# A change to a kernel

A Trainium2 kernel in raw Bass. Each change is traced through the code before it is run; then its result is given, and at the end why.

## The inputs

From the reference program:

~~~python
D_MODEL = 1024
BATCH = 1
SEQ = 512
DEPTH = 1
DEC_BATCH = 8
DEC_SEQ = 1
PAST_LEN = 4096
PAGE_SIZE = 128
A_GROUPS = 4
A_GROUP_W = 128
A_WIDTH = A_GROUPS * A_GROUP_W
CHUNK = 128
B_HEADS = 8
B_HEAD_DIM = 64
B_WIDTH = B_HEADS * B_HEAD_DIM
MOBA_BLOCK = 256
MOBA_TOPK = 3
Q_CHUNK = 8
MIX_WIDTH = A_WIDTH + B_WIDTH
IN_WIDTH = 3 * A_WIDTH + 4 * B_WIDTH
SPLIT_AT = (A_WIDTH, 2 * A_WIDTH, 3 * A_WIDTH, 3 * A_WIDTH + B_WIDTH,
            3 * A_WIDTH + 2 * B_WIDTH, 3 * A_WIDTH + 3 * B_WIDTH)
EPS = 1e-6
NEG = -1e30
kernel_name = "hymba_sgu_moba_alibi_step"
_drawn_inputs = setup_inputs
def setup_inputs(seed: int = 0) -> dict:
    key = jax.random.key(seed)
    ks = jax.random.split(key, 16)
    n_pages = PAST_LEN // PAGE_SIZE
    n_used = DEC_BATCH * n_pages
    n_phys = (n_used * 5 + 3) // 4
    perm = jax.random.permutation(ks[0], n_phys)
    page_table = perm[:n_used].reshape(DEC_BATCH, n_pages).astype(jnp.int32)
    nrm = jax.random.normal
    return {
        "x_prompt": nrm(ks[1], (BATCH, SEQ, D_MODEL), jnp.float32),
        "x_sample": nrm(ks[2], (DEC_BATCH, DEC_SEQ, D_MODEL), jnp.float32),
        "cache_k": nrm(ks[3], (DEPTH, n_phys, PAGE_SIZE, B_HEADS, B_HEAD_DIM), jnp.float32),
        "cache_v": nrm(ks[4], (DEPTH, n_phys, PAGE_SIZE, B_HEADS, B_HEAD_DIM), jnp.float32),
        "page_table": page_table,
        "g_pre": 1.0 + 0.05 * nrm(ks[5], (DEPTH, D_MODEL), jnp.float32),
        "w_in": nrm(ks[6], (DEPTH, D_MODEL, IN_WIDTH), jnp.float32) * D_MODEL ** -0.5,
        "sgu_gain": 1.0 + 0.05 * nrm(ks[7], (DEPTH, A_GROUPS, A_GROUP_W), jnp.float32),
        "sgu_w": nrm(ks[8], (DEPTH, A_GROUPS, CHUNK, CHUNK), jnp.float32) * CHUNK ** -0.5,
        "sgu_b": 1.0 + 0.1 * nrm(ks[9], (DEPTH, A_GROUPS, CHUNK), jnp.float32),
        "g_branch_a": 1.0 + 0.05 * nrm(ks[10], (DEPTH, A_WIDTH), jnp.float32),
        "g_branch_b": 1.0 + 0.05 * nrm(ks[11], (DEPTH, B_WIDTH), jnp.float32),
        "w_out": nrm(ks[12], (DEPTH, MIX_WIDTH, D_MODEL), jnp.float32) * MIX_WIDTH ** -0.5,
        "g_post": 1.0 + 0.05 * nrm(ks[13], (DEPTH, D_MODEL), jnp.float32),
    }
def setup_inputs(seed=0):
    import zlib
    import numpy as np
    out = dict(_drawn_inputs(seed))
    spreads = {}
    factors = {}
    for name, (base, spread) in spreads.items():
        noise = np.random.default_rng([zlib.crc32(name.encode()), seed]).standard_normal(out[name].shape)
        drawn = base * np.exp(spread * noise) if base else spread * noise
        out[name] = __import__('jax').numpy.asarray(drawn.astype(out[name].dtype))
    for name, factor in factors.items():
        out[name] = (out[name] * factor).astype(out[name].dtype)
    return out
~~~

## The kernel

This version passes the check below. Parts that the changes do not touch are left out, as marked.

~~~python
import concourse.bass as bass
import concourse.mybir as mybir
from contextlib import ExitStack
F32 = mybir.dt.float32
BF16 = mybir.dt.bfloat16
I32 = mybir.dt.int32
U32 = mybir.dt.uint32
ALU = mybir.AluOpType
ACT = mybir.ActivationFunctionType
AX = mybir.AxisListType
P = 128
D = 1024
KC = D // P
SEQ = 512
NT = SEQ // P
B = 8
H, HD = 8, 64
W = 512
G = 4
PAST = 4096
PAGE = 128
NPAGE = PAST // PAGE
BLK = 256
NB = PAST // BLK
TOP = 3
SQUARED = {"pj": ("va", "ga", "gb"), "spj": ("va", "ga")}
ROWS = PAGE // 2
EPS = 1e-6
SCALE = HD ** -0.5
NEG = -1e30
RING = 2048
SLOPES = [2.0 ** -(h + 1) for h in range(H)]
CHUNKS = ["k", "q", "v", "u", "va", "ga", "gb"]
COL = {"u": 0, "va": 1, "ga": 2, "q": 3, "k": 4, "v": 5, "gb": 6}
SUMS = 6
PARTS = 4
SHARE = 8
AHEAD = 5
SLOTS = NB + 2
PAIRS = H // 2
LOAD_BEHIND = {2: 0, 3: 1, 4: 2, 5: 3, 6: 4, 7: 5, 8: 6}
HEAD = [2 * (x % 4) + x // 4 for x in range(H)]
BIG = 3.0e38
def v_queue(b, k):
    if b < B - 1:
        return "POOL" if k == TOP - 1 else "SP"
    return ("SP", "POOL", "ACT")[k]
def make_plan():
    pairs = [(p, i) for p in range(PAIRS) for i in range(NT)]
    last = QUARTERS - 1
    lanes, spans, needs, rank = {}, {}, {}, {}
    def lane(eng, name, priority):
        lanes[eng, name] = []
        rank[eng, name] = priority
    def add(eng, name, s, lasts, *deps):
        lanes[eng, name].append(s)
        spans[eng, s] = lasts
        needs[eng, s] = deps
    for eng, names in (("PE", "gate score first turned attention side sample project"), ("ACT", "square score exp turn sample side evacuate fetch"),
                       ("DVE", "first " + DVE_LANES), ("POOL", POOL_LANES), ("SP", "weights spread rows residual fetch gather"),
                       ("Q", "value key weight")):
        for i, name in enumerate(names.split()):
            lane(eng, name, i)
    def project(s, lasts, *deps):
        add("PE", "project", s, lasts, *deps)
    def spj(c):
        name = CHUNKS[c]
        weights = [("Q", ("w", c))] if c else [("Q", ("w0", x)) for x in range(QUARTERS)]
        add("PE", "sample", ("spj", c), 1.9, *weights, *([] if c else [("DVE", ("xs",)), ("PE", ("rs",))]))
        extra = {"k": [("DVE", ("rs",))], "ga": [("DVE", ("spj", 4)), ("SP", ("vns",))],
                 "gb": [("DVE", ("spj", 1)), ("SP", ("krow", NT))]}.get(name, [])
        add("ACT", "sample", ("spj", c), {"va": 0.8, "ga": 0.8}.get(name, 0.35), ("PE", ("spj", c)), *extra)
        if name == "k":
            add("SP", "rows", ("krow", NT), 2.0, ("ACT", ("spj", c)))
        if name == "q":
            add("DVE", "sample", ("spj", c), 0.9, ("ACT", ("spj", c)))
            add("SP", "spread", ("qst",), 2.0, ("ACT", ("spj", c)))
            add("SP", "spread", ("qb", 0), 4.0, ("SP", ("qst",)))
        if name == "v":
            add("SP", "rows", ("vrow", NT), 2.0, ("ACT", ("spj", c)))
        if name == "va":
            add("POOL", "tiny", ("spj", c), 0.9, ("ACT", ("spj", c)))
            add("DVE", "sample", ("spj", c), 1.1, ("POOL", ("spj", c)))
            add("SP", "rows", ("vns",), 2.0, ("DVE", ("spj", c)))
        if name == "ga":
            add("PE", "sample", ("ra",), 0.3, ("ACT", ("spj", c)))
            add("DVE", "sample", ("ra",), 0.2, ("PE", ("ra",)))
            add("POOL", "tiny", ("spj", c), 0.9, ("DVE", ("ra",)))
            add("DVE", "sample", ("spj", c), 0.4, ("POOL", ("spj", c)))
    def kt(t):
        add("PE", "side", ("kt", t), 0.5, ("ACT", ("pj", 0, t)))
        add("ACT", "side", ("kt", t), 0.6, ("PE", ("kt", t)))
    def sg(t):
        add("PE", "side", ("sg", t), 1.4, ("DVE", ("pj", 4, t)))
        add("DVE", "groups", ("sg", t), 1.3, ("PE", ("sg", t)))
    for t in range(NT):
# ... lines 97 to 100 left out
        if t == 0:
            add("ACT", "square", ("xs",), 1.3, ("Q", ("xs",)))
            add("POOL", "root", ("xs",), 1.4, ("ACT", ("xs",)))
            add("PE", "first", ("xs",), 0.5, ("Q", ("xs",)))
            add("DVE", "first", ("xs",), 0.3, ("PE", ("xs",)))
            add("PE", "first", ("rs",), 0.3, ("POOL", ("xs",)))
            add("DVE", "first", ("rs",), 0.2, ("PE", ("rs",)))
    for c in range(len(CHUNKS)):
        spj(c)
        name = CHUNKS[c]
# ... lines 111 to 166 left out
    def turn_y(t):
        for half in range(2):
            project(("yt", t, half), 0.5, ("DVE", ("pj", 6, t)))
            add("DVE", "out", ("yt", t, half), 0.7, ("PE", ("yt", t, half)))
    def out(t, half):
        for x in range(QUARTERS):
            s = ("op", t, half) if x == last else ("op0", t, half, x)
            project(s, TILE_US / QUARTERS, *([("DVE", ("yt", t, 1)), ("Q", ("w", 7 + half))] if x == 0 else []))
        add("ACT", "evacuate", ("op", t, half), 0.8, ("PE", ("op", t, half)))
        add("DVE", "out", ("op", t, half), 0.8, ("ACT", ("op", t, half)), ("SP", ("res",)))
        if half == 1:
            add("POOL", "root", ("op", t, 1), 1.0, ("DVE", ("op", t, 1)))
            add("DVE", "scale", ("opf", t), 1.3, ("POOL", ("op", t, 1)))
            add("SP", "rows", ("yrow", t), 0.5, ("DVE", ("opf", t)))
    for t in range(NT):
# ... lines 182 to 210 left out
                deps = [("PE", ("ptr",) + pairs[a - 1] + (hh,))] if a >= 1 else []
                add("DVE", "attention", s + (hh,), 0.3 + 0.14 * (i + 1), ("PE", s), *deps)
                add("ACT", "exp", s + (hh,), 0.5 + 0.11 * (i + 1), ("DVE", s + (hh,)))
    add("SP", "residual", ("res",), 2.5, ("PE", ("pv", PAIRS - 1, NT - 1)), ("SP", ("vrow", NT)))
    for b in range(B):
        for n in range(NB):
            last_read = (NB * b + n - SLOTS) // NB
# ... lines 218 to 259 left out
        for hh in range(2):
# ... lines 261 to 269 left out
        for hh in range(2):
# ... lines 271 to 282 left out
    for half in range(2):
# ... lines 284 to 290 left out
    for half in range(2):
# ... lines 292 to 342 left out
        _, x, s, start = best
        eng = x[0]
# ... lines 345 to 360 left out
    left = {x: line[heads[x]] for x, line in lanes.items() if heads[x] < len(line)}
    assert not left, left
    return plan
PLAN_START = {"PE": 3.6, "ACT": 2.8, "DVE": 1.0, "POOL": 6.3, "SP": 18.0, "Q": 12.0}
LANDED = [(("x", 0), 4.3), (("x", 1), 10.5), (("x", 2), 12.5), (("x", 3), 14.5), (("xs",), 5.5), (("w", 1), 24.0),
          (("w0", 0), 5.8), (("w0", 1), 7.2), (("w0", 2), 8.6), (("w0", 3), 10.0)]
TILE_US, KEY_US, VALUE_US, LAG, MARGIN, SLACK, QUARTERS = 7.2, 1.65, 1.8, 0.25, 0.3, 0.05, 4
DVE_LANES = "attention groups norm out scale gate sample score tail"
POOL_LANES = "extract root tiny load fetch"
def hymba_kernel(nc, x_prompt, x_sample, cache_k, cache_v, page_table, g_pre, w_in, sgu_gain, sgu_w,
                 sgu_b, g_branch_a, g_branch_b, w_out, g_post,
                 y_prompt, y_sample, k_prompt, v_prompt, k_sample, v_sample, sgu_v_sample):
    PLAN = make_plan()
    ORDER = PLAN
    pa_use, sb_use = {}, {}
# ... lines 376 to 380 left out
            sb_use[s + (1,)] = len(sb_use)
        if s[0] in ("xs", "rr", "spj", "wt", "kt", "sg", "ptr", "turn", "yt", "fina", "fopa", "fin2", "fop"):
            sb_use[s] = len(sb_use)
    n_phys = cache_k.shape[1]
    k_rows = cache_k.rearrange("l g (p r) h d -> (l g p) (r h d)", r=2)
    v_pages = cache_v.rearrange("l g (p r) h d -> (l g) p r (h d)", r=2)
    x_rows = x_prompt.rearrange("b (t p) d -> (b t) p d", p=P)
# ... lines 388 to 390 left out
    y_rows = y_prompt.rearrange("b (t p) d -> (b t) p d", p=P)
# ... lines 392 to 399 left out
    q_rows = nc.dram_tensor("q_rows", [B, W], F32, kind="Internal").ap()
    ctx = ExitStack()
    with ctx:
        def sb(name, shape, dt=F32):
            return ctx.enter_context(nc.sbuf_tensor(name, shape, dt))
        def pb(name):
            return ctx.enter_context(nc.psum_tensor(name, [P, 512], F32))
        def sem(name):
            return ctx.enter_context(nc.semaphore(name))
        K = sb("K", [P, SLOTS, 2, W])
# ... lines 410 to 417 left out
        V = sb("V", [P, H * TOP, 2, HD])
        ksum = sb("ksum", [P, SUMS, W])
        win = sb("win", [P, 64])
        g128 = sb("g128", [P, 32])
        gT = sb("gT", [P, 32])
        selw = sb("selw", [32, 32], I32)
        selT = sb("selT", [32, 2, 32], I32)
        selP = sb("selP", [32, 2, 32], I32)
        qb = sb("qb", [P, W])
# ... lines 427 to 430 left out
        junk = sb("junk", [P, W], BF16)
# ... lines 432 to 435 left out
        one = sb("one", [P, 1])
# ... lines 437 to 444 left out
        yas = sb("yas", [P, P])
        vns = sb("vns", [P, P])
        mix = sb("mix", [P, P])
        obs = sb("obs", [P, P + 2])
        xs2 = sb("xs2", [P, 2, P])
# ... lines 450 to 454 left out
        rs = sb("rs", [P, 2])
        group = sb("group", [P, G])
        qsc = sb("qsc", [P, PAIRS])
        msum = sb("msum", [P, 48])
        rstd = sb("rstd", [P, 48])
# ... lines 460 to 481 left out
        MT = sb("MT", [H, B])
# ... lines 483 to 497 left out
        PA = [pb("PA0"), pb("PA1")]
        SB = [pb("SB0"), pb("SB1"), pb("SB2")]
        PO = pb("PO")
        DC = pb("DC")
        GB = pb("GB")
# ... lines 503 to 509 left out
        s_slowz = sem("sample_tables_cleared")
# ... lines 511 to 514 left out
        s_k = [sem(f"k_block_loaded{n}") for n in range(NB)]
        s_v = [sem("v_rows_loaded0"), sem("v_rows_loaded1")]
        s_vp = [sem("v_rows_loaded_by_pool0"), sem("v_rows_loaded_by_pool1")]
        s_store = sem("stored")
# ... lines 519 to 521 left out
        s_ms = sem("mean_square_ready")
        s_mso = sem("mean_square_of_y_ready")
        s_rs = sem("rstd_ready")
        pa_full = [sem("pa_full0"), sem("pa_full1")]
        pa_free = [sem("pa_free0"), sem("pa_free1")]
# ... lines 527 to 532 left out
        s_sq = sem("out_squared")
# ... lines 534 to 551 left out
        s_psm = sem("decode_sum_ready")
        s_obs = [sem("decode_rows_gathered0"), sem("decode_rows_gathered1")]
        s_ones = sem("ones_made")
        s_w0 = [sem(f"first_weights_loaded{x}") for x in range(QUARTERS)]
        s_diag = sem("rstd_diagonal_ready")
        s_qst = sem("q_rows_stored")
        s_qb = sem("q_row_spread")
# ... lines 559 to 563 left out
        s_xres = sem("x_residual_loaded")
        s_yo = sem("y_tile_ready")
# ... lines 566 to 571 left out
        def ones(rows, cols):
            return one[0:rows, :].broadcast_to([rows, cols])
# ... lines 574 to 577 left out
        xres = [qT[:, 0:2, :], qT[:, 2:4, :], kT[:, 0:2, :], kT[:, 2:4, :]]
        pT_flat = pT[:, :, :, :].rearrange("p x j q -> p x (j q)")
        stage = [pr[:, :, :], pT_flat[:, :, :], v[:, 2:4, :], vn[:, :, :]]
# ... lines 581 to 589 left out
        def w_src(c):
            if c < len(CHUNKS):
                o = COL[CHUNKS[c]] * W
                return w_in_v[:, :, o:o + W]
            return w_out_v[:, :, (c - len(CHUNKS)) * W:(c - len(CHUNKS) + 1) * W]
        def w_wait(eng, c):
            if c == 0:
                for x in range(QUARTERS):
                    eng.wait_ge(s_w0[x], 16)
            elif c % 2 == 0:
                eng.wait_ge(s_w[0], 16 * (c // 2))
            else:
                eng.wait_ge(s_w[1], 16 * (c // 2 + 1))
        def pa_full_wait(eng, step):
            n = pa_use[step]
            eng.wait_ge(pa_full[n % 2], n // 2 + 1)
        def pa_evac_wait(eng, step):
            n = pa_use[step]
            eng.wait_ge(pa_free[n % 2], n // 2 + 1)
        def pa_begin(eng, step):
            n = pa_use[step]
            if n >= 2:
                eng.wait_ge(pa_free[n % 2], n // 2)
            return PA[n % 2]
        def sb_full_wait(eng, step):
            n = sb_use[step]
            eng.wait_ge(sb_full[n % 3], n // 3 + 1)
        def sb_evac_wait(eng, step):
            n = sb_use[step]
            eng.wait_ge(sb_free[n % 3], n // 3 + 1)
        def sb_begin(eng, step):
            n = sb_use[step]
            if n >= 3:
                eng.wait_ge(sb_free[n % 3], n // 3)
            return SB[n % 3]
        def sb_bank(step):
            return SB[sb_use[step] % 3]
        def sb_filled(ins, step):
            ins.then_inc(sb_full[sb_use[step] % 3], 1)
        def sb_emptied(ins, step):
            ins.then_inc(sb_free[sb_use[step] % 3], 1)
# ... lines 631 to 640 left out
        sq_use = {}
# ... lines 642 to 648 left out
        def fetch_v(eng, b, hh, k, j, name):
            regs = [eng.alloc_register(f"{name}{b}_{hh}_{k}_{j}_{i}") for i in range(4)]
            row = TOP + 2 * k + j
            eng.load(regs, selP[row:row + 1, b % 2, 4 * hh:4 * hh + 4])
            for i in range(4):
                page = eng.snap(regs[i], min_val=0, max_val=n_phys - 1)
                x = 4 * hh + i
                eng.dma_start(V[j * ROWS:(j + 1) * ROWS, x * TOP + k, :, :],
                              v_pages[bass.ds(page, 1), :, :, HEAD[x] * HD:(HEAD[x] + 1) * HD]
                              .rearrange("a p r d -> p (a r) d")).then_inc((s_vp if v_queue(b, k) == "POOL" else s_v)[hh], 16)
            for r in regs:
                eng.free_register(r)
        def sum_rows(eng, b, n):
            eng.wait_ge(s_k[n], 16 * (b + 1))
            if n < SUMS and b >= 1:
                eng.wait_ge(s_scr, b)
            if n in (4, 5) and b == 0:
                sb_full_wait(eng, ("xs",))
            if n >= SUMS:
                eng.wait_ge(s_gs, G * b + (n - SUMS) // 4 + 1)
            at = (NB * b + n) % SLOTS
            eng.tensor_tensor(ksum[:, n % SUMS, :], K[:, at, 0, :], K[:, at, 1, :], ALU.add).then_inc(s_dsum, 1)
        def multiply_selected(eng, b, which, name):
            rows = {}
            for x in which:
                rows.setdefault(x // H, []).append(x % H)
            for k, heads in rows.items():
                regs = [eng.alloc_register(f"blk{name}{b}_{k}_{x}") for x in heads]
                eng.load(regs, selT[k:k + 1, b % 2, heads[0]:heads[-1] + 1])
                for x, r in zip(heads, regs):
                    col = HEAD[x] * HD
                    n = eng.snap(r, min_val=0, max_val=SLOTS - 1)
                    last = eng.tensor_tensor(kq[:, x * TOP + k, :, :],
                                             K[:, bass.ds(n, 1), :, col:col + HD].rearrange("p a r d -> p (a r) d"),
                                             qb[:, col:col + HD].unsqueeze(1).broadcast_to([P, 2, HD]), ALU.mult)
                for r in regs:
                    eng.free_register(r)
            return last
        def wait_v(eng, b, hh):
            by_pool = sum(v_queue(x, k) == "POOL" for x in range(b + 1) for k in range(TOP))
            eng.wait_ge(s_v[hh], 16 * 4 * 2 * (TOP * (b + 1) - by_pool))
            if by_pool:
                eng.wait_ge(s_vp[hh], 16 * 4 * 2 * by_pool)
        def wait_v_free(eng, b, hh):
            if b >= 1:
                eng.wait_ge(dc_full, dc_use[(f"pv{hh}", b - 1)] + 1)
        @block.sync
        def _(sp):
            def load_x(t):
                sp.dma_start(x_tile[t], x_rows[t].rearrange("p (a b) -> p a b", a=2)).then_inc(s_xt[t], 16)
# ... lines 699 to 706 left out
            for dst, src in ((gab[:, 0:4], g_branch_a.rearrange("l (k p) -> p (l k)", p=P)),
                             (gab[:, 4:8], g_branch_b.rearrange("l (k p) -> p (l k)", p=P)),
                             (sgub[:, :], sgu_b.rearrange("l g t -> t (l g)")),
                             (gain[:, :], sgu_gain.rearrange("l g c -> l (g c)").broadcast_to([P, W]))):
                sp.dma_start(dst, src, allow_slow_non_contiguous=True).then_inc(s_small, 16)
            def load_sample_tables():
                sp.wait_ge(s_slowz, 1)
                for j in range(G):
                    rows = slice(32 * j, 32 * j + 32)
                    sp.dma_start(gains[rows, :], sgu_gain[:, j, :].broadcast_to([32, P])).then_inc(s_slow, 16)
                    sp.dma_start(w00[rows, :], sgu_w[:, j, 0, 0:1].broadcast_to([32, 1])).then_inc(s_slow, 16)
                    sp.dma_start(b00[rows, :], sgu_b[:, j, 0:1].broadcast_to([32, 1])).then_inc(s_slow, 16)
                    sp.dma_start(gposts[rows, :, :], gpost_cols[:, :, j, :].broadcast_to([32, 2, P])).then_inc(s_slow, 16)
                    sp.dma_start(xs2[32 * j:32 * j + B, :, :], xs_cols[:, :, j, :]).then_inc(s_slow, 16)
            for s in PLAN["SP"]:
                kind = s[0]
# ... lines 723 to 740 left out
                elif kind == "wl":
                    c = s[1]
                    pa_full_wait(sp, ("pj", c - 2, NT - 1))
                    sp.wait_ge(s_k[NB - 1], 16 * (LOAD_BEHIND[c] + 1))
                    sp.dma_start(wbuf[:, c % 2, :, :], w_src(c)).then_inc(s_w[c % 2], 16)
                elif kind == "vns":
# ... lines 747 to 753 left out
                elif kind == "qb":
# ... lines 755 to 757 left out
                    else:
                        sp.wait_ge(s_ext, b)
                        sp.wait_ge(s_extp, b)
                    sp.dma_start(qb[:, :], q_rows[b:b + 1, :].broadcast_to([P, W])).then_inc(s_qb, 16)
                    if b == 0:
                        load_sample_tables()
# ... lines 764 to 768 left out
                elif kind == "obs":
# ... lines 770 to 773 left out
                    for j in range(G):
                        sp.dma_start(obs[32 * j + b:32 * j + b + 1, :], osb[32 * j:32 * j + 1, b % 2, :]).then_inc(s_obs[b % 2], 16)
                elif kind == "res":
                    sp.wait_ge(s_ptused, PAIRS * NT)
                    sp.wait_ge(s_vrow_stored, 16 * (NT + G))
                    for t in range(NT):
                        sp.dma_start(xres[t], x_rows[t].rearrange("p (a b) -> p a b", a=2)).then_inc(s_xres, 16)
                    sp.dma_start(gpost, g_post.broadcast_to([P, D])).then_inc(s_xres, 16)
                elif kind == "yrow":
                    t = s[1]
                    sp.wait_ge(s_yo, t + 1)
                    sp.dma_start(y_rows[t], xres[t].rearrange("p a b -> p (a b)")).then_inc(s_store, 16)
            sp.wait_ge(s_sout, 1)
            for j in range(2):
                sp.dma_start(ys_rows[:, :, j, :], xs2[32 * j:32 * j + B, :, :]).then_inc(s_store, 16)
            sp.wait_ge(s_krow_stored, 16 * (NT + G))
            sp.wait_ge(s_vns_stored, 16 * G)
            sp.wait_ge(s_vrow_stored, 16 * (NT + G))
            sp.wait_ge(s_store, 16 * (NT + G))
        @block.gpsimd
        def _(pool):
            n_pool = [0]
            def link(ins):
                n_pool[0] += 1
                ins.then_inc(s_pool, 1)
                pool.wait_ge(s_pool, n_pool[0])
# ... lines 800 to 811 left out
            link(pool.memset(nhalf[:, :], -0.5))
            link(pool.iota(poff[:, :], [[0, 1]], base=0, channel_multiplier=1, allow_small_or_imprecise_dtypes=True))
            link(pool.tensor_scalar_add(poff[ROWS:P, :], poff[ROWS:P, :], -float(ROWS)))
            def make_kidx():
                pool.wait_ge(s_pt, 16)
                link(pool.tensor_copy(ptbf[:, :, :, :], ptb))
                for j in range(2):
                    p0 = j * ROWS
                    link(pool.tensor_scalar(kidx[p0:p0 + ROWS, :, :], ptbf[p0:p0 + ROWS, :, :, j], float(ROWS),
                                            poff[p0:p0 + ROWS, 0:1], ALU.mult, ALU.add))
                link(pool.memset(one[:, :], 1.0))
                link(pool.memset(win[:, :], 0.0))
                link(pool.memset(win[:, 31:32], 1.0))
                link(pool.memset(g128[:, :], 0.0))
                for p in range(PAIRS):
                    link(pool.memset(qsc[0:HD, p:p + 1], SCALE / SLOPES[2 * p]))
                    link(pool.memset(qsc[HD:P, p:p + 1], SCALE / SLOPES[2 * p + 1]))
                pool.memset(selw[:, :], 0).then_inc(s_ones, 1)
            def load_k(m):
                b, n = divmod(m, NB)
                if m >= AHEAD:
                    bb, nn = divmod(m - AHEAD, NB)
                    pool.wait_ge(s_k[nn], 16 * (bb + 1))
                pool.indirect_dma_start(K[:, m % SLOTS, :, :].rearrange("p r w -> p (r w)"), None, k_rows,
                                        bass.IndirectOffsetOnAxis(ap=kidx[:, b, n:n + 1], axis=0)
                                        ).then_inc(s_k[n], 16)
            def make_rstd(s, rows, col, n=1):
                if s[0] == "op":
                    pool.wait_ge(s_mso, mso_no[s])
                elif s[0] in ("fin1", "ffd"):
                    pool.wait_ge(dc_free, dc_use[s] + 1)
                elif s[0] == "spj" and CHUNKS[s[1]] == "ga":
                    pool.wait_ge(dc_free, dc_use[("ra",)] + 1)
                else:
                    pool.wait_ge(s_ms, ms_no[s])
                at = slice(col, col + n)
                if s[0] in ("fin1", "ffd"):
                    pool.tensor_tensor(rstd[0:rows, at], msum[0:rows, at], nhalf[0:rows, 0:n], ALU.pow).then_inc(s_rs, 1)
                    return
                link(pool.tensor_scalar_add(rstd[0:rows, at], msum[0:rows, at], EPS))
                pool.tensor_tensor(rstd[0:rows, at], rstd[0:rows, at], nhalf[0:rows, 0:n], ALU.pow).then_inc(s_rs, 1)
            def make_constants():
                link(pool.iota(alibi[:, :], [[1, SEQ]], base=-(SEQ - P), channel_multiplier=-1,
                               allow_small_or_imprecise_dtypes=True))
                link(pool.affine_select(out=alibi[:, :], in_=alibi[:, :], compare_op=ALU.is_ge, fill=NEG,
                                        base=SEQ - P, pattern=[[-1, SEQ]], channel_multiplier=1))
                link(pool.iota(dist[:, :], [[1, 2]], base=-PAST, channel_multiplier=2,
                               allow_small_or_imprecise_dtypes=True))
                for x in range(H):
                    link(pool.tensor_scalar(calibi[:, x, :], dist[:, :], SLOPES[HEAD[x]], None, ALU.mult))
                    link(pool.memset(slope256[:, x:x + 1], SLOPES[HEAD[x]] * BLK))
                link(pool.iota(iota16[:, :], [[1, NB]], base=0, channel_multiplier=0,
                               allow_small_or_imprecise_dtypes=True))
                pool.wait_ge(s_ws, 16)
                for g in range(G):
                    link(pool.affine_select(out=ws_rows[:, g, :], in_=ws_rows[:, g, :], compare_op=ALU.is_ge,
                                            fill=0.0, base=0, pattern=[[-1, P]], channel_multiplier=1))
                link(pool.memset(pnw[:, :, :], 0.0))
                link(pool.tensor_tensor(same8[:, :], ident[0:H, 0:G], ident[0:H, G:H], ALU.add))
                link(pool.memset(half8[:, :], 1.0))
                link(pool.affine_select(out=half8[:, 0:1], in_=half8[:, 0:1], compare_op=ALU.is_ge, fill=0.0,
                                        base=G - 1, pattern=[[0, 1]], channel_multiplier=-1))
                link(pool.affine_select(out=half8[:, 1:2], in_=half8[:, 1:2], compare_op=ALU.is_ge, fill=0.0,
                                        base=-G, pattern=[[0, 1]], channel_multiplier=1))
                link(pool.tensor_tensor(last_row[:, :], ident[:, B - 1:B], ident[:, 32 + B - 1:32 + B], ALU.add))
                for j in (2, 3):
                    link(pool.tensor_tensor(last_row[:, :], last_row[:, :], ident[:, 32 * j + B - 1:32 * j + B], ALU.add))
                link(pool.memset(obs[:, :], 1.0))
                link(pool.tensor_scalar(obs[:, :], obs[:, :], last_row[:, 0:1], None, ALU.subtract))
                pool.memset(osb[:, :, :], 0.0).then_inc(s_const, 1)
            def clear_sample_tables():
                link(pool.memset(group[:, :], 0.0))
                for j in range(G):
                    link(pool.memset(group[32 * j:32 * j + 32, j:j + 1], 1.0))
                pool.memset(xs2[:, :, :], 0.0).then_inc(s_slowz, 1)
            for s in PLAN["POOL"]:
                kind = s[0]
                if kind == "xn":
                    make_rstd(s, P, s[1])
                elif kind == "xs":
                    pool.wait_ge(s_ms, ms_no[s])
                    link(pool.tensor_scalar_add(rstd[0:B, 4:5], msum[0:B, 4:5], EPS))
                    link(pool.tensor_tensor(rstd[0:B, 4:5], rstd[0:B, 4:5], nhalf[0:B, 0:1], ALU.pow))
                    pool.tensor_scalar(rstd[0:B, 5:6], rstd[0:B, 4:5], SCALE, None, ALU.mult).then_inc(s_rs, 1)
                elif kind == "ex":
                    b = s[1]
                    pool.wait_ge(s_top, b + 1)
                    multiply_selected(pool, b, range(H * TOP - SHARE, H * TOP), "p").then_inc(s_extp, 1)
                elif kind == "const":
                    clear_sample_tables()
                    make_constants()
                elif kind == "fetch":
                    b, hh, k, j = s[1:]
# ... lines 905 to 929 left out
                    load_k(NB * b + n)
        @block.tensor
        def _(pe):
            pe.wait_ge(s_ident, 1)
            def dc_begin(s):
                if dc_use[s] >= 1:
                    pe.wait_ge(dc_free, dc_use[s])
            def sample_columns(s, w, src, kcs=range(KC)):
                bank = sb_begin(pe, s)
                for kc in kcs:
                    for j in range(G):
                        last = pe.matmul(bank[32 * j:32 * j + 32, 0:P], src[:, kc, :], w[:, kc, j * P:(j + 1) * P],
                                         start=(kc == kcs[0]), stop=(kc == kcs[-1]), tile_position=(0, 32 * j))
                sb_filled(last, s)
            def group_sum(s, cols, done):
                dc_begin(s)
                pe.wait_ge(*done)
                n = cols.shape[-1]
                for x in range(n):
                    for j in range(G):
                        last = pe.matmul(DC[32 * j:32 * j + 32, 0:1], fold[:, :], cols[:, x:x + 1], start=(x == 0),
                                         stop=(x == n - 1), tile_position=(0, 32 * j))
                last.then_inc(dc_full, 1)
            for s in ORDER["PE"]:
# ... lines 954 to 976 left out
                elif kind in ("pj0", "pj"):
# ... lines 978 to 995 left out
                    if kind == "pj":
                        last.then_inc(pa_full[pa_use[s] % 2], 1)
                elif kind == "spj":
                    c = s[1]
                    w_wait(pe, c)
                    if c == 0:
                        sb_evac_wait(pe, ("xs",))
                    sample_columns(s, wbuf[:, c % 2, :, :], hTs)
                elif kind == "rs":
                    dc_begin(s)
                    pe.wait_ge(s_rs, rs_no[("xs",)])
                    for j in range(G):
                        last = pe.matmul(DC[32 * j:32 * j + 32, 0:2], ident[0:B, 0:32], rstd[0:B, 4:6],
# ... lines 1009 to 1174 left out
        def _(act):
# ... lines 1176 to 1179 left out
            def link(ins):
                n_act[0] += 1
                ins.then_inc(s_act, 1)
                act.wait_ge(s_act, n_act[0])
            squared = []
            wide_junk = pT_flat[:, 0, :].bitcast(BF16)
            def mean_square(src, rows, col, width, n, done, at=0):
                if squared and at == 0:
                    act.wait_ge(*squared[-1])
                squared.append((done, n))
                out = wide_junk if src.shape[-1] > W else junk
                return act.activation(out[0:rows, at:at + src.shape[-1]], src, ACT.Square,
                                      scale=float(width) ** -0.5, accum_out=msum[0:rows, col:col + 1])
            n_ms, n_sq = [0], [0]
            def mean_squares(src, rows, col, width):
                n_ms[0] += 1
                mean_square(src, rows, col, width, n_ms[0], s_ms).then_inc(s_ms, 1)
            def group_squares(src, rows, col):
                n_ms[0] += 1
                for g in range(G):
                    last = mean_square(src[:, g * P:(g + 1) * P], rows, col + g, P, n_ms[0], s_ms, at=g * P)
                last.then_inc(s_ms, 1)
            def half_square(src, rows, col):
                n_sq[0] += 1
                mean_square(src, rows, col, D, n_sq[0], s_sq).then_inc(s_sq, 1)
            for s in ORDER["ACT"]:
# ... lines 1206 to 1298 left out
                elif kind == "op":
                    t, half = s[1], s[2]
                    n = pa_use[s]
                    pa_full_wait(act, s)
                    half_square(PA[n % 2][:, :], P, 40 + 2 * t + half)
                elif kind == "fopa":
# ... lines 1305 to 1329 left out
                elif kind == "fin1":
# ... lines 1331 to 1335 left out
                    if hh == 0:
                        n_ms[0] += 1
                        act.wait_ge(*squared[-1])
                    last = act.activation(junk[:, HD * hh:HD * hh + HD], obs[:, HD * hh:HD * hh + HD], ACT.Square,
                                          scale=rdenw[:, hh:hh + 1], accum_out=msum[:, 34 + hh:35 + hh])
                    if hh == 1:
                        last.then_inc(s_ms, 1)
                        squared.append((s_ms, n_ms[0]))
            act.wait_ge(s_sout, 1)
            for j in range(2, G):
                act.dma_start(ys_rows[:, :, j, :], xs2[32 * j:32 * j + B, :, :]).then_inc(s_store, 16)
        @block.vector
        def _(dve):
            n_dve = [0]
            def link(ins):
                n_dve[0] += 1
                ins.then_inc(s_dve, 1)
                dve.wait_ge(s_dve, n_dve[0])
            def rstd_wait(s):
                dve.wait_ge(s_rs, rs_no[s])
            for s in ORDER["DVE"]:
                kind = s[0]
                if kind == "wt":
                    dve.wait_ge(s_const, 1)
# ... lines 1360 to 1386 left out
                elif kind == "pj":
                    c, t = s[1], s[2]
                    name = CHUNKS[c]
                    if name == "q":
                        sb_evac_wait(dve, ("rr",))
                        pa_full_wait(dve, s)
                        n = pa_use[s]
                        dve.wait_ge(s_ones, 1)
                        dve.scalar_tensor_tensor(out=qT[:, t, :], in0=PA[n % 2][:, :], scalar=qsc[:, t:t + 1], in1=rrow,
                                                 op0=ALU.mult, op1=ALU.mult).then_inc(pa_free[n % 2], 1)
# ... lines 1397 to 1409 left out
                elif kind == "rs":
                    dve.wait_ge(dc_full, dc_use[s] + 1)
                    dve.tensor_copy(rs[:, :], DC[:, 0:2]).then_inc(dc_free, 1)
                elif kind == "ra":
                    dve.wait_ge(dc_full, dc_use[s] + 1)
                    dve.tensor_copy(msum[:, 36:37], DC[:, 0:1]).then_inc(dc_free, 1)
                elif kind == "spj":
                    name = CHUNKS[s[1]]
                    if name == "q":
                        dve.wait_ge(s_slowz, 1)
                        sb_evac_wait(dve, s)
                        link(dve.tensor_tensor(mix[:, :], qs[:, :], ks[:, :], ALU.mult))
                        link(dve.tensor_reduce(sn[:, :], mix[:, :].rearrange("p (x d) -> p x d", x=2), AX.X, ALU.add))
                        dve.tensor_tensor(snw[:, :].rearrange("p (x j) -> p x j", x=2),
                                          sn[:, :].unsqueeze(2).broadcast_to([P, 2, G]),
                                          group[:, :].unsqueeze(1).broadcast_to([P, 2, G]), ALU.mult).then_inc(s_snr, 1)
                    if name == "va":
                        dve.wait_ge(s_slow, 16 * 5 * G)
# ... lines 1428 to 1431 left out
                        link(dve.tensor_scalar(mix[:, :], vns[:, :], w00[:, 0:1], b00[:, 0:1], ALU.mult, ALU.add))
                        dve.tensor_tensor(yas[:, :], yas[:, :], mix[:, :], ALU.mult).then_inc(s_yas, 1)
                    if name == "ga":
                        rstd_wait(s)
# ... lines 1436 to 1477 left out
                elif kind == "op":
                    t, half = s[1], s[2]
                    n = pa_use[s]
                    dve.wait_ge(s_sq, sq_use[s] + 1)
                    if t == 0 and half == 0:
                        dve.wait_ge(s_xres, 16 * (NT + 1))
                    dve.tensor_tensor(stage[t][:, half, :], PA[n % 2][:, :], gpost[:, half * W:(half + 1) * W],
                                      ALU.mult).then_inc(pa_free[n % 2], 1)
                    if half == 1:
                        dve.tensor_tensor(msum[:, 41 + 2 * t:42 + 2 * t], msum[:, 40 + 2 * t:41 + 2 * t],
                                          msum[:, 41 + 2 * t:42 + 2 * t], ALU.add).then_inc(s_mso, 1)
                elif kind == "opf":
                    t = s[1]
                    rstd_wait(("op", t, 1))
                    pa_evac_wait(dve, ("op", t, 1))
                    dve.scalar_tensor_tensor(out=xres[t], in0=stage[t], scalar=rstd[:, 41 + 2 * t:42 + 2 * t],
                                             in1=xres[t], op0=ALU.mult, op1=ALU.add).then_inc(s_yo, 1)
                elif kind == "sn":
                    dve.wait_ge(dc_full, dc_use[s] + 1)
                    dve.tensor_copy(snT[:, :], DC[0:H, 0:B]).then_inc(dc_free, 1)
                elif kind == "ks":
                    sum_rows(dve, s[1], s[2])
                elif kind == "ga":
                    b = s[1]
                    dve.wait_ge(s_gs, G * (b + 1))
                    dve.wait_ge(s_qb, 16 * (b + 1))
                    dve.tensor_tensor(sumq, GB[:, :], qb[:, :], ALU.mult).then_inc(s_gate, 1)
                    dve.wait_ge(s_gate, b + 1)
                    if b == 0:
                        dve.wait_ge(s_ones, 1)
                    link(dve.tensor_reduce(g128[:, 0:H].rearrange("p (x j) -> p j x", x=2),
                                           sumq.rearrange("p (j x d) -> p j x d", j=G, x=2), AX.X, ALU.add))
# ... lines 1510 to 1526 left out
                    link(dve.tensor_copy(vals[:, :, 0], topi[:, 0:TOP]))
                    dve.transpose(selT[:, b % 2, :], selw[:, :]).then_inc(s_top, 1)
                    dve.wait_ge(s_top, b + 1)
                elif kind == "pg":
# ... lines 1531 to 1545 left out
                    link(dve.tensor_copy(selw[0:H, TOP:3 * TOP].rearrange("h (k j) -> h k j", j=2), vals[:, :, 1:3]))
                    dve.transpose(selP[:, b % 2, :], selw[:, :]).then_inc(s_sel, 1)
                elif kind == "ex":
                    b, part = s[1], s[2]
# ... lines 1550 to 1659 left out
_INS = ['x_prompt', 'x_sample', 'cache_k', 'cache_v', 'page_table', 'g_pre', 'w_in', 'sgu_gain', 'sgu_w',
        'sgu_b', 'g_branch_a', 'g_branch_b', 'w_out', 'g_post']
_OUTS = [(1, SEQ, D), (B, 1, D), (1, 1, SEQ, H, HD), (1, 1, SEQ, H, HD), (1, B, 1, H, HD), (1, B, 1, H, HD),
         (1, B, 1, W)]
def kernel(**inputs):
# ... lines 1665 to 1670 left out
    for name in _INS:
        a = _np.ascontiguousarray(inputs[name])
        arrays[f"in_{name}"] = a
        args.append(nc.dram_tensor(f"in_{name}", a.shape, _mybir.dt.from_np(a.dtype), kind="ExternalInput").ap())
    for i, shape in enumerate(_OUTS):
        args.append(nc.dram_tensor(f"out_{i}", shape, F32, kind="ExternalOutput").ap())
# ... lines 1677 to 1680 left out
~~~

## The check

Each version is built for the chip and then run in the instruction-level simulator with its race detector on. The run must end, and the outputs must be finite and agree with the reference within bounds. A version can fail by a data race, a semaphore race, a deadlock, NaN or inf, wrong values, a read of memory that it has not written, or a refusal by the build. The simulator fills memory that was never written with NaN and refuses most reads of bytes that still belong to an earlier tile.

## Change 1, to the kernel above

~~~diff
--- before.py
+++ after.py
@@ -38,7 +38,8 @@
 AHEAD = 5
 SLOTS = NB + 2
 PAIRS = H // 2
-LOAD_BEHIND = {2: 0, 3: 1, 4: 2, 5: 3, 6: 4, 7: 5, 8: 6}
+RESIDUAL_BEHIND = 6
+LOAD_BEHIND = {2: 0, 3: 1, 4: 2, 5: 3, 6: 4, 7: 6, 8: 6}
 HEAD = [2 * (x % 4) + x // 4 for x in range(H)]
 BIG = 3.0e38
 def v_queue(b, k):
@@ -58,7 +59,7 @@
         needs[eng, s] = deps
     for eng, names in (("PE", "gate score first turned attention side sample project"), ("ACT", "square score exp turn sample side evacuate fetch"),
                        ("DVE", "first " + DVE_LANES), ("POOL", POOL_LANES), ("SP", "weights spread rows residual fetch gather"),
-                       ("Q", "value key weight")):
+                       ("Q", "residual value weight key")):
         for i, name in enumerate(names.split()):
             lane(eng, name, i)
     def project(s, lasts, *deps):
@@ -66,7 +67,7 @@
     def spj(c):
         name = CHUNKS[c]
         weights = [("Q", ("w", c))] if c else [("Q", ("w0", x)) for x in range(QUARTERS)]
-        add("PE", "sample", ("spj", c), 1.9, *weights, *([] if c else [("DVE", ("xs",)), ("PE", ("rs",))]))
+        add("PE", "sample", ("spj", c), 1.9, *weights, *([] if c else [("DVE", ("xs",)), ("POOL", ("xs",))]))
         extra = {"k": [("DVE", ("rs",))], "ga": [("DVE", ("spj", 4)), ("SP", ("vns",))],
                  "gb": [("DVE", ("spj", 1)), ("SP", ("krow", NT))]}.get(name, [])
         add("ACT", "sample", ("spj", c), {"va": 0.8, "ga": 0.8}.get(name, 0.35), ("PE", ("spj", c)), *extra)
@@ -103,8 +104,8 @@
             add("POOL", "root", ("xs",), 1.4, ("ACT", ("xs",)))
             add("PE", "first", ("xs",), 0.5, ("Q", ("xs",)))
             add("DVE", "first", ("xs",), 0.3, ("PE", ("xs",)))
-            add("PE", "first", ("rs",), 0.3, ("POOL", ("xs",)))
-            add("DVE", "first", ("rs",), 0.2, ("PE", ("rs",)))
+            add("PE", "sample", ("rs",), 0.3, ("POOL", ("xs",)))
+            add("DVE", "sample", ("rs",), 0.2, ("PE", ("rs",)))
     for c in range(len(CHUNKS)):
         spj(c)
         name = CHUNKS[c]
@@ -173,9 +174,9 @@
             s = ("op", t, half) if x == last else ("op0", t, half, x)
             project(s, TILE_US / QUARTERS, *([("DVE", ("yt", t, 1)), ("Q", ("w", 7 + half))] if x == 0 else []))
         add("ACT", "evacuate", ("op", t, half), 0.8, ("PE", ("op", t, half)))
-        add("DVE", "out", ("op", t, half), 0.8, ("ACT", ("op", t, half)), ("SP", ("res",)))
+        add("DVE", "out", ("op", t, half), 0.8, ("PE", ("op", t, half)), *([("ACT", ("op", t, 1))] if half else []), ("Q", ("res",)))
         if half == 1:
-            add("POOL", "root", ("op", t, 1), 1.0, ("DVE", ("op", t, 1)))
+            add("POOL", "root", ("op", t, 1), 0.7, ("DVE", ("op", t, 1)))
             add("DVE", "scale", ("opf", t), 1.3, ("POOL", ("op", t, 1)))
             add("SP", "rows", ("yrow", t), 0.5, ("DVE", ("opf", t)))
     for t in range(NT):
@@ -211,7 +212,8 @@
                 deps = [("PE", ("ptr",) + pairs[a - 1] + (hh,))] if a >= 1 else []
                 add("DVE", "attention", s + (hh,), 0.3 + 0.14 * (i + 1), ("PE", s), *deps)
                 add("ACT", "exp", s + (hh,), 0.5 + 0.11 * (i + 1), ("DVE", s + (hh,)))
-    add("SP", "residual", ("res",), 2.5, ("PE", ("pv", PAIRS - 1, NT - 1)), ("SP", ("vrow", NT)))
+    add("SP", "residual", ("res",), 2.5, ("PE", ("pv", PAIRS - 1, NT - 1)), ("SP", ("vrow", NT)), ("Q", ("k", RESIDUAL_BEHIND, NB - 1)))
+    add("Q", "residual", ("res",), 7.0, ("SP", ("res",)))
     for b in range(B):
         for n in range(NB):
             last_read = (NB * b + n - SLOTS) // NB
@@ -361,8 +363,8 @@
     left = {x: line[heads[x]] for x, line in lanes.items() if heads[x] < len(line)}
     assert not left, left
     return plan
-PLAN_START = {"PE": 3.6, "ACT": 2.8, "DVE": 1.0, "POOL": 6.3, "SP": 18.0, "Q": 12.0}
-LANDED = [(("x", 0), 4.3), (("x", 1), 10.5), (("x", 2), 12.5), (("x", 3), 14.5), (("xs",), 5.5), (("w", 1), 24.0),
+PLAN_START = {"PE": 4.5, "ACT": 3.5, "DVE": 1.0, "POOL": 8.4, "SP": 20.0, "Q": 12.0}
+LANDED = [(("x", 0), 4.3), (("x", 1), 13.2), (("x", 2), 17.5), (("x", 3), 19.5), (("xs",), 6.2), (("w", 1), 24.0),
           (("w0", 0), 5.8), (("w0", 1), 7.2), (("w0", 2), 8.6), (("w0", 3), 10.0)]
 TILE_US, KEY_US, VALUE_US, LAG, MARGIN, SLACK, QUARTERS = 7.2, 1.65, 1.8, 0.25, 0.3, 0.05, 4
 DVE_LANES = "attention groups norm out scale gate sample score tail"
@@ -381,6 +383,7 @@
             sb_use[s + (1,)] = len(sb_use)
         if s[0] in ("xs", "rr", "spj", "wt", "kt", "sg", "ptr", "turn", "yt", "fina", "fopa", "fin2", "fop"):
             sb_use[s] = len(sb_use)
+    pa_steps = list(pa_use)
     n_phys = cache_k.shape[1]
     k_rows = cache_k.rearrange("l g (p r) h d -> (l g p) (r h d)", r=2)
     v_pages = cache_v.rearrange("l g (p r) h d -> (l g) p r (h d)", r=2)
@@ -552,6 +555,7 @@
         s_psm = sem("decode_sum_ready")
         s_obs = [sem("decode_rows_gathered0"), sem("decode_rows_gathered1")]
         s_ones = sem("ones_made")
+        s_clear = sem("q_row_cleared")
         s_w0 = [sem(f"first_weights_loaded{x}") for x in range(QUARTERS)]
         s_diag = sem("rstd_diagonal_ready")
         s_qst = sem("q_rows_stored")
@@ -610,6 +614,8 @@
             n = pa_use[step]
             if n >= 2:
                 eng.wait_ge(pa_free[n % 2], n // 2)
+                if pa_steps[n - 2][0] == "op":
+                    eng.wait_ge(s_sq, sq_use[pa_steps[n - 2]] + 1)
             return PA[n % 2]
         def sb_full_wait(eng, step):
             n = sb_use[step]
@@ -775,6 +781,7 @@
                         sp.dma_start(obs[32 * j + b:32 * j + b + 1, :], osb[32 * j:32 * j + 1, b % 2, :]).then_inc(s_obs[b % 2], 16)
                 elif kind == "res":
                     sp.wait_ge(s_ptused, PAIRS * NT)
+                    sp.wait_ge(s_k[NB - 1], 16 * (RESIDUAL_BEHIND + 1))
                     sp.wait_ge(s_vrow_stored, 16 * (NT + G))
                     for t in range(NT):
                         sp.dma_start(xres[t], x_rows[t].rearrange("p (a b) -> p a b", a=2)).then_inc(s_xres, 16)
@@ -782,14 +789,17 @@
                 elif kind == "yrow":
                     t = s[1]
                     sp.wait_ge(s_yo, t + 1)
-                    sp.dma_start(y_rows[t], xres[t].rearrange("p a b -> p (a b)")).then_inc(s_store, 16)
+                    if t < NT - 1:
+                        sp.dma_start(y_rows[t], xres[t].rearrange("p a b -> p (a b)")).then_inc(s_store, 16)
+                    else:
+                        sp.dma_start(y_rows[t][:, 0:W], xres[t][:, 0, :]).then_inc(s_store, 16)
             sp.wait_ge(s_sout, 1)
             for j in range(2):
                 sp.dma_start(ys_rows[:, :, j, :], xs2[32 * j:32 * j + B, :, :]).then_inc(s_store, 16)
             sp.wait_ge(s_krow_stored, 16 * (NT + G))
             sp.wait_ge(s_vns_stored, 16 * G)
             sp.wait_ge(s_vrow_stored, 16 * (NT + G))
-            sp.wait_ge(s_store, 16 * (NT + G))
+            sp.wait_ge(s_store, 16 * (NT + 1 + G))
         @block.gpsimd
         def _(pool):
             n_pool = [0]
@@ -812,6 +822,18 @@
             link(pool.memset(nhalf[:, :], -0.5))
             link(pool.iota(poff[:, :], [[0, 1]], base=0, channel_multiplier=1, allow_small_or_imprecise_dtypes=True))
             link(pool.tensor_scalar_add(poff[ROWS:P, :], poff[ROWS:P, :], -float(ROWS)))
+            link(pool.memset(one[:, :], 1.0))
+            link(pool.memset(win[:, :], 0.0))
+            link(pool.memset(win[:, 31:32], 1.0))
+            link(pool.memset(g128[:, :], 0.0))
+            for p in range(PAIRS):
+                link(pool.memset(qsc[0:HD, p:p + 1], SCALE / SLOPES[2 * p]))
+                link(pool.memset(qsc[HD:P, p:p + 1], SCALE / SLOPES[2 * p + 1]))
+            pool.memset(selw[:, :], 0).then_inc(s_ones, 1)
+            link(pool.memset(group[:, :], 0.0))
+            for j in range(G):
+                link(pool.memset(group[32 * j:32 * j + 32, j:j + 1], 1.0))
+            pool.memset(xs2[:, :, :], 0.0).then_inc(s_slowz, 1)
             def make_kidx():
                 pool.wait_ge(s_pt, 16)
                 link(pool.tensor_copy(ptbf[:, :, :, :], ptb))
@@ -819,14 +841,6 @@
                     p0 = j * ROWS
                     link(pool.tensor_scalar(kidx[p0:p0 + ROWS, :, :], ptbf[p0:p0 + ROWS, :, :, j], float(ROWS),
                                             poff[p0:p0 + ROWS, 0:1], ALU.mult, ALU.add))
-                link(pool.memset(one[:, :], 1.0))
-                link(pool.memset(win[:, :], 0.0))
-                link(pool.memset(win[:, 31:32], 1.0))
-                link(pool.memset(g128[:, :], 0.0))
-                for p in range(PAIRS):
-                    link(pool.memset(qsc[0:HD, p:p + 1], SCALE / SLOPES[2 * p]))
-                    link(pool.memset(qsc[HD:P, p:p + 1], SCALE / SLOPES[2 * p + 1]))
-                pool.memset(selw[:, :], 0).then_inc(s_ones, 1)
             def load_k(m):
                 b, n = divmod(m, NB)
                 if m >= AHEAD:
@@ -845,7 +859,7 @@
                 else:
                     pool.wait_ge(s_ms, ms_no[s])
                 at = slice(col, col + n)
-                if s[0] in ("fin1", "ffd"):
+                if s[0] in ("op", "fin1", "ffd"):
                     pool.tensor_tensor(rstd[0:rows, at], msum[0:rows, at], nhalf[0:rows, 0:n], ALU.pow).then_inc(s_rs, 1)
                     return
                 link(pool.tensor_scalar_add(rstd[0:rows, at], msum[0:rows, at], EPS))
@@ -879,11 +893,6 @@
                 link(pool.memset(obs[:, :], 1.0))
                 link(pool.tensor_scalar(obs[:, :], obs[:, :], last_row[:, 0:1], None, ALU.subtract))
                 pool.memset(osb[:, :, :], 0.0).then_inc(s_const, 1)
-            def clear_sample_tables():
-                link(pool.memset(group[:, :], 0.0))
-                for j in range(G):
-                    link(pool.memset(group[32 * j:32 * j + 32, j:j + 1], 1.0))
-                pool.memset(xs2[:, :, :], 0.0).then_inc(s_slowz, 1)
             for s in PLAN["POOL"]:
                 kind = s[0]
                 if kind == "xn":
@@ -898,7 +907,6 @@
                     pool.wait_ge(s_top, b + 1)
                     multiply_selected(pool, b, range(H * TOP - SHARE, H * TOP), "p").then_inc(s_extp, 1)
                 elif kind == "const":
-                    clear_sample_tables()
                     make_constants()
                 elif kind == "fetch":
                     b, hh, k, j = s[1:]
@@ -930,6 +938,9 @@
                     load_k(NB * b + n)
         @block.tensor
         def _(pe):
+            pe.wait_ge(s_clear, 1)
+            for _ in range(2):
+                pe.matmul(GB[:, :], qb[:, 0:P], qb[:, :], start=True, stop=True)
             pe.wait_ge(s_ident, 1)
             def dc_begin(s):
                 if dc_use[s] >= 1:
@@ -1344,6 +1355,8 @@
             act.wait_ge(s_sout, 1)
             for j in range(2, G):
                 act.dma_start(ys_rows[:, :, j, :], xs2[32 * j:32 * j + B, :, :]).then_inc(s_store, 16)
+            act.wait_ge(s_yo, NT + 1)
+            act.dma_start(y_rows[NT - 1][:, W:D], xres[NT - 1][:, 1, :]).then_inc(s_store, 16)
         @block.vector
         def _(dve):
             n_dve = [0]
@@ -1353,6 +1366,7 @@
                 dve.wait_ge(s_dve, n_dve[0])
             def rstd_wait(s):
                 dve.wait_ge(s_rs, rs_no[s])
+            dve.memset(qb[:, :], 0.0).then_inc(s_clear, 1)
             for s in ORDER["DVE"]:
                 kind = s[0]
                 if kind == "wt":
@@ -1478,20 +1492,24 @@
                 elif kind == "op":
                     t, half = s[1], s[2]
                     n = pa_use[s]
-                    dve.wait_ge(s_sq, sq_use[s] + 1)
+                    pa_full_wait(dve, s)
                     if t == 0 and half == 0:
                         dve.wait_ge(s_xres, 16 * (NT + 1))
                     dve.tensor_tensor(stage[t][:, half, :], PA[n % 2][:, :], gpost[:, half * W:(half + 1) * W],
                                       ALU.mult).then_inc(pa_free[n % 2], 1)
                     if half == 1:
-                        dve.tensor_tensor(msum[:, 41 + 2 * t:42 + 2 * t], msum[:, 40 + 2 * t:41 + 2 * t],
-                                          msum[:, 41 + 2 * t:42 + 2 * t], ALU.add).then_inc(s_mso, 1)
+                        dve.wait_ge(s_sq, sq_use[s] + 1)
+                        dve.scalar_tensor_tensor(out=msum[:, 41 + 2 * t:42 + 2 * t], in0=msum[:, 40 + 2 * t:41 + 2 * t],
+                                                 scalar=EPS, in1=msum[:, 41 + 2 * t:42 + 2 * t], op0=ALU.add,
+                                                 op1=ALU.add).then_inc(s_mso, 1)
                 elif kind == "opf":
                     t = s[1]
                     rstd_wait(("op", t, 1))
                     pa_evac_wait(dve, ("op", t, 1))
-                    dve.scalar_tensor_tensor(out=xres[t], in0=stage[t], scalar=rstd[:, 41 + 2 * t:42 + 2 * t],
-                                             in1=xres[t], op0=ALU.mult, op1=ALU.add).then_inc(s_yo, 1)
+                    for part in ([slice(0, 1), slice(1, 2)] if t == NT - 1 else [slice(0, 2)]):
+                        dve.scalar_tensor_tensor(out=xres[t][:, part, :], in0=stage[t][:, part, :],
+                                                 scalar=rstd[:, 41 + 2 * t:42 + 2 * t], in1=xres[t][:, part, :],
+                                                 op0=ALU.mult, op1=ALU.add).then_inc(s_yo, 1)
                 elif kind == "sn":
                     dve.wait_ge(dc_full, dc_use[s] + 1)
                     dve.tensor_copy(snT[:, :], DC[0:H, 0:B]).then_inc(dc_free, 1)
~~~

### Trace

1. Hunks in order.
- `RESIDUAL_BEHIND = 6` is new; `LOAD_BEHIND[7]` goes from 5 to 6 (SP wait on `s_k[15]`).
- Plan: Q lanes gain "residual" and are reordered; `spj` 0 depends on POOL `xs`; `rs` moves to lane "sample".
- Plan: DVE `op` depends on PE `op`, on ACT only for half 1, and on Q `res`; SP `res` depends on Q `("k", 6, 15)`; new timings.
- `pa_steps` list; new semaphore `s_clear`.
- `pa_begin`: extra PE wait on `s_sq` when the bank's previous user was an `op`.
- SP `res`: wait `s_k[15] >= 112`.
- SP `yrow`: tile 3 stores only columns 0:512; the final `s_store` wait becomes 16*9.
- POOL: memsets of `one, win, g128, qsc, selw, group, xs2` move to the start; `clear_sample_tables` is removed; `make_rstd` skips the EPS add for `op`.
- PE: waits `s_clear`, two matmuls into `GB` from `qb`.
- ACT: waits `s_yo >= 5`, stores columns 512:1024 of tile 3.
- DVE: memset of `qb` increments `s_clear`; `op` waits `pa_full` instead of `s_sq` before reading `PA`; EPS is folded into the `msum` sum; `opf` is split in two for t = 3.

2. The output-projection banks `PA0`, `PA1`. Each is `[P, 512]` fp32, 2048 bytes a partition, one whole bank. The lines per `op` step with n = `pa_use[s]`:
- PE increments `pa_full[n % 2]` on the last matmul. The `op` matmul lines on PE are left out, but both readers wait through `pa_full_wait`.
- ACT: `pa_full_wait(act, s)`, then `half_square(PA[n % 2][:, :], P, 40 + 2 * t + half)`, an activation reading all 128 partitions and 512 columns, `.then_inc(s_sq, 1)`. Its other wait, `act.wait_ge(*squared[-1])`, is on ACT's own earlier square.
- DVE before the change: `dve.wait_ge(s_sq, sq_use[s] + 1)`, then `dve.tensor_tensor(stage[t][:, half, :], PA[n % 2][:, :], ...)`.
- DVE after: `pa_full_wait(dve, s)`, then the same read.

Does anything still order ACT's read of the bank against DVE's read? For t = 0, half = 0, both wait for `pa_full[n % 2] >= n // 2 + 1`. DVE also waits `s_xres >= 80`, which counts DMAs and says nothing of ACT's square of this step. ACT waits on nothing that DVE raises for this step. For half = 1 the wait on `s_sq` remains but stands after the `tensor_tensor` on `PA`, so it guards only the `msum` sum. For (1, 0), (2, 1) and (3, 1) the picture is the same. At (2, 1) and (3, 1) DVE's earlier `s_sq` wait at (t-1, 1) covers the previous square, not this step's. One increment by PE releases both engines onto the same bank and all four quadrants.

3. Are two reads harmless here? The Trainium skill, "PSUM — Partial Sum Buffer", states that two engines on one bank and quadrant at once raise a collision error, reads against reads included. It reports ScalarE-read with VectorE-read as measured on trn2, with wrong data for colliding readers. ACT's activation over 512 columns and DVE's `tensor_tensor` over the same 512 columns have no semaphore between them at any of the eight `op` steps. This is a PSUM bank conflict, and the missing order holds on every schedule.

4. The write-after-read side of the same banks. `pa_free[n % 2]` now shows only that DVE has read. `pa_begin` adds `eng.wait_ge(s_sq, sq_use[pa_steps[n - 2]] + 1)`, so PE's next write into the bank also waits for ACT's square. That line closes the PE-against-ACT hazard and leaves step 2's pair untouched. The lines filling `sq_use` are left out.

5. The `qb` memset and the warm-up matmuls. DVE writes `qb` and increments `s_clear` to 1; PE waits for 1 and reads `qb[:, 0:P]` (128 by 128) and `qb[:, :]` (128 by 512, fp32 SBUF) into `GB`, 512 fp32, one bank, with `start=True`. The first read follows a write under that name. Does the DMA `("qb", 0)` overwrite `qb` while these matmuls read it? The plan places it behind `qst`, behind ACT `spj` q, which follows PE `spj` 1. The Trainium skill, "TensorE: Matmul & The Clock Gate", states that matmuls start and end in program order, so `sb_filled` of `spj` 1 implies that the warm-up finished. The SP waits for `qst` and for b = 0 are left out. The later matmuls into `GB` and their start flags are left out too; the warm-up leaves zeros there.

6. The moved POOL memsets. Each but the last of a group is `link`ed. `selw` increments `s_ones` once and `xs2` increments `s_slowz` once, as before. The printed readers keep their waits: `dve.wait_ge(s_ones, 1)`, `dve.wait_ge(s_slowz, 1)`, and `sp.wait_ge(s_slowz, 1)` ahead of the DMAs into `xs2`. `clear_sample_tables` held no waits of its own. The `s_pt` wait stays in `make_kidx`, guarding `ptb`, which the memsets do not touch.

7. EPS. DVE computes `(msum[40+2t] + EPS) + msum[41+2t]` into column 41+2t after `s_sq >= sq_use[s] + 1`. ACT is the producer of `s_sq` on the printed lines, and that count includes both halves' squares. POOL waits on `s_mso`, then raises `msum` to `nhalf` into `rstd`. For t = 0 this is column 41, for t = 3 column 47, inside `[P, 48]`. The value equals the old add followed by pow. Both tensor inputs are SBUF from partition 0 and the scalar is an immediate.

8. `s_yo` and `s_store`. Tiles 0, 1, 2 bring `s_yo` to 1, 2, 3; tile 3 brings 4 with part 0 and 5 with part 1, in DVE's FIFO order. SP waits for 4 and stores `xres[3][:, 0, :]`; ACT waits for 5 and stores `xres[3][:, 1, :]`. The parts are disjoint, so SP's DMA does not meet DVE's second write. Stores on `s_store`: SP 4 + 2, ACT 2 + 1, 9 DMAs, 144 = 16 * (4 + 1 + 4), the full total. ACT's wait for 5 comes after its whole plan loop, when every square has been issued, so no cycle forms there.

9. The new SP waits. `s_k[15] >= 112` needs block 15 of batch 6, m = 111. The weights of chunk 7 now wait for 112, as chunk 8 does (`LOAD_BEHIND[8] = 6`). K loads rest on the decode work of earlier batches, whose SP steps must be queued ahead of `res`. The plan records the dependency on `("Q", ("k", 6, 15))`, and the scheduler that orders the queue is left out. The printed lines show no cycle. Batch 7's increment of `s_k[15]` comes at m = 127, issued after the wait on m = 122, long after m = 111 was waited on at m = 116, so 112 is met by batch 6's DMA alone.

10. Plan order of `rs`. In lane "sample", `rs` is added before `spj` 0, so PE keeps it first. `dc_use` is built in lines left out.

11. Weighing. Steps 4 to 10 close on printed lines or rest on omitted lines with no fault visible. Steps 2 and 3 give a fault on every schedule: ACT and DVE read the same `PA` bank with no order, first at `("op", 0, 0)`. A plan-induced hang or race earlier in the run is only possible. The forecast is a failure by a PSUM bank conflict on `PA`, reported as a data race.

Verdict before the run: it fails with a data race (chance of passing: 17 in 100).

### Result

The version failed with a data race.

~~~text
PsumBankConflict: PSUM bank conflict (core 0): DVE READ(PA0) and the earlier Activation READ(PA0) both use PSUM bank 0, partitions 0-31, and nothing orders them: the earlier instruction is Activation instruction #158 and engine DVE is only synchronized with Activation instructions through #157.
Prior Instruction I-7736 : ACT Activation wait:S[mean_square_ready]>=19 out=[dt.bfloat16@junk_set:[[512, 128], [1, 512]], dt.float32@msum_set+40:[[48, 128], [1, 1]]] in=[dt.float32@PA0_set:[[512, 128], [1, 512]], 0, 0.03125, 0] func=ActivationFunctionType.Square  update:S[out_squared]++1
Current Instruction I-10198 : DVE TensorTensor wait:S[x_residual_loaded]>=80 out=[dt.float32@pr_set:[[1024, 128], [1, 512]]] in=[dt.float32@PA0_set:[[512, 128], [1, 512]], dt.float32@v_set:[[2048, 128], [1, 512]]] op=AluOpType.mult  update:S[pa_free0]++1
~~~

## Trying a fix

Step 2 found it: DVE's TensorTensor, released by x_residual_loaded >= 80, and Activation #158, the Square updating out_squared, both read PA0; DVE knows only #157. Every op read needs its own s_sq wait first; the plan edge to ACT must return for both halves so queues agree.

~~~diff
--- before.py
+++ after.py
@@ -175,5 +175,5 @@
             project(s, TILE_US / QUARTERS, *([("DVE", ("yt", t, 1)), ("Q", ("w", 7 + half))] if x == 0 else []))
         add("ACT", "evacuate", ("op", t, half), 0.8, ("PE", ("op", t, half)))
-        add("DVE", "out", ("op", t, half), 0.8, ("PE", ("op", t, half)), *([("ACT", ("op", t, 1))] if half else []), ("Q", ("res",)))
+        add("DVE", "out", ("op", t, half), 0.8, ("ACT", ("op", t, half)), ("Q", ("res",)))
         if half == 1:
             add("POOL", "root", ("op", t, 1), 0.7, ("DVE", ("op", t, 1)))
@@ -1493,5 +1493,5 @@
                     t, half = s[1], s[2]
                     n = pa_use[s]
-                    pa_full_wait(dve, s)
+                    dve.wait_ge(s_sq, sq_use[s] + 1)
                     if t == 0 and half == 0:
                         dve.wait_ge(s_xres, 16 * (NT + 1))
@@ -1499,5 +1499,4 @@
                                       ALU.mult).then_inc(pa_free[n % 2], 1)
                     if half == 1:
-                        dve.wait_ge(s_sq, sq_use[s] + 1)
                         dve.scalar_tensor_tensor(out=msum[:, 41 + 2 * t:42 + 2 * t], in0=msum[:, 40 + 2 * t:41 + 2 * t],
                                                  scalar=EPS, in1=msum[:, 41 + 2 * t:42 + 2 * t], op0=ALU.add,
~~~

Each ACT square now completes before DVE reads the same bank, and the square itself follows pa_full, so all eight op steps are ordered on PA0 and PA1. The earlier s_sq wait also covers the msum sum. The restored plan edge keeps ACT's step ahead of DVE's wait. No count changes. The changed plan order, the residual wait at 112 and the split last store could still expose a second fault, but their printed counts close, so passing is likely. Chance of passing: 83 in 100.

The patched version failed with a data race.

~~~text
RaceCondition: Single-core race (core 0)
WRITE(junk) without proper synchronization with prior op WRITE(junk) which is Activation instruction #186, but this WRITE is only synchronized with Activation instructions through #185.
Prior Instruction I-7921 : ACT Activation wait:S[out_squared]>=7 out=[dt.bfloat16@junk_set:[[512, 128], [1, 64]], dt.float32@msum_set+34:[[48, 128], [1, 1]]] in=[dt.float32@obs_set:[[130, 128], [1, 64]], 0, dt.float32@rdenw_set:[[2, 128], [1, 1]], 0] func=ActivationFunctionType.Square 
Current Instruction I-7924 : ACT Activation wait:S[out_squared]>=7 out=[dt.bfloat16@junk_set:[[512, 128], [1, 512]], dt.float32@msum_set+47:[[48, 128], [1, 1]]] in=[dt.float32@PA1_set:[[512, 128], [1, 512]], 0, 0.03125, 0] func=ActivationFunctionType.Square  update:S[out_squared]++1
~~~

### A second try, on top of the first

The PA0 fault is gone; the run went on past it, and a fault that it hid now shows. Instruction #186 is the first fin1 square: it writes 64 columns of junk and msum column 34, but raises no semaphore and adds nothing to squared. I-7924 is the square of op (3, 1): msum column 40 + 2*3 + 1 = 47. Its mean_square therefore waits on the same entry, out_squared >= 7, and rewrites all of junk. The change's new timings and plan edges, or the restored edge, likely set op (3, 1) between the two fin1 halves. The second half has the mirrored slip: it waits on nothing before writing junk beside op's square. The first half must be finished before ACT goes on, the second must wait on squared[-1], and n_ms must count where s_ms is raised.

~~~diff
--- before.py
+++ after.py
@@ -1345,10 +1345,11 @@
                     else:
                         act.wait_ge(dc_free, dc_use[("pv1", B - 1)] + 1)
-                    if hh == 0:
-                        n_ms[0] += 1
-                        act.wait_ge(*squared[-1])
+                    act.wait_ge(*squared[-1])
                     last = act.activation(junk[:, HD * hh:HD * hh + HD], obs[:, HD * hh:HD * hh + HD], ACT.Square,
                                           scale=rdenw[:, hh:hh + 1], accum_out=msum[:, 34 + hh:35 + hh])
-                    if hh == 1:
+                    if hh == 0:
+                        link(last)
+                    else:
+                        n_ms[0] += 1
                         last.then_inc(s_ms, 1)
                         squared.append((s_ms, n_ms[0]))
~~~

After link, ACT has waited out its first fin1 square, so any square placed between the halves may rewrite junk. The second half then waits for that square. Both waits count increments of instructions already issued on ACT, so they add no cycle, and s_ms keeps one increment for the pair. s_act gains one count, which matters only if a left-out line counts it elsewhere. Other tail steps that the new plan reorders may hide a further race, but passing is more likely. Chance of passing: 80 in 100.

The patched version passed the check.

The run confirms both repairs together; the patched version was not run on a chip. They cure both faults: ACT's square precedes DVE's `PA` read, and `junk` writes are ordered. DVE's early read is given up, and the extra `s_sq` wait in `pa_begin` is now redundant. The first cause asks for the plan edge "for both halves", but half 1 had kept `("ACT", ("op", t, 1))`. "waits on nothing" says too much: a printed `else` branch, whose condition is left out, waits on `dc_free`. That wait names no square of ACT, and no printed line makes the second half wait for the square of `op` (3, 1). No run tested the second half's wait alone.

## Why change 1 failed

The rule that decides the first fault is in the Trainium skill, "PSUM — Partial Sum Buffer": two engines on one bank and quadrant at once collide, reads against reads included. In the passing kernel DVE's `s_sq` wait stood ahead of the read. By that page a chip is harmed when the two reads overlap: status 1004 and mostly wrong data for the readers.

The second fault is a write after a write on one engine. Queue order alone does not order two ACT writes to `junk` for the race detector. `mean_square` waits on the last entry of `squared`, so a write to `junk` that neither raises a semaphore nor enters that list passes only while no other square that writes the same columns falls between it and its pair. The message shows the square of `op` (3, 1) behind the first half; which edit of the plan put it there is not shown, since the scheduler is left out. No printed line reads `junk`, so the printed code shows no output that this write after a write would change on a chip.

The trace in hindsight. Steps 2 and 3 decided the first fault, and they hold. The trace named no second fault: step 11 called a race brought by the plan only possible, and no step followed the writes to `junk`. Step 7 says that the value equals the old one. That holds only up to rounding: (a + EPS) + b and (a + b) + EPS may differ in the last bits of fp32. Steps 2, 4, 5, 9 and 10 rested partly on left-out lines: PE's `op` matmuls, the filling of `sq_use`, the SP waits for `qst` and b = 0, the later `GB` matmuls, the scheduler, `dc_use`. The patched version leaves the `qb` memset, the warm-up matmuls, the waits for `s_k[15]` and the split store of tile 3 untouched. Its pass supports steps 5 to 10 for the simulator under that version's plan, not for a chip.

To carry over. When a change removes or moves a wait so that ScalarE and VectorE both consume one PSUM bank straight after the matmul's semaphore, check that a semaphore still orders the two readers against each other; on PSUM two reads of one bank and quadrant by different engines at the same time collide. When a change also alters the plan, check that each write to a shared scratch tile is waited for before the next step that touches the same bytes, whichever step the plan makes that.
